# A change to a kernel

A Trainium2 kernel in raw Bass. Each change is traced through the code before it is run; then its result is given, and at the end why.

## The inputs

From the reference program:

~~~python
D_MODEL = 1024
BATCH = 1
SEQ = 4096
DEPTH = 1
D_MIX = D_MODEL
POOL_WIDTH = D_MIX // 2
RWKV_WIDTH = D_MIX - POOL_WIDTH
POOL_WINDOWS = (2, 4, 8, 16)
POOL_GROUPS = len(POOL_WINDOWS)
POOL_GROUP_DIM = POOL_WIDTH // POOL_GROUPS
RWKV_HEAD_DIM = 64
RWKV_HEADS = RWKV_WIDTH // RWKV_HEAD_DIM
DECAY_LORA = 64
ICLR_LORA = 64
GN_EPS = 64e-5
NORM_EPS = 1e-6
OFF_POOL_V = 0
OFF_POOL_G = OFF_POOL_V + POOL_WIDTH
OFF_R = OFF_POOL_G + POOL_WIDTH
OFF_K = OFF_R + RWKV_WIDTH
OFF_V = OFF_K + RWKV_WIDTH
OFF_WD = OFF_V + RWKV_WIDTH
OFF_AD = OFF_WD + DECAY_LORA
OFF_RG = OFF_AD + ICLR_LORA
D_IN_PROJ = OFF_RG + RWKV_WIDTH
SHIFT_COLS = OFF_RG - OFF_R
kernel_name = "hymba_pool_rwkv7_hybrid"
_drawn_inputs = setup_inputs
def setup_inputs(seed: int = 0) -> dict:
    key = jax.random.key(seed)
    ks = jax.random.split(key, 24)
    f = jnp.float32
    L = DEPTH
    nrm = lambda k, shp, sc: jax.random.normal(k, shp, f) * sc
    return {
        "x": jax.random.normal(ks[0], (BATCH, SEQ, D_MODEL), f),
        "c": jax.random.normal(ks[1], (BATCH, D_MODEL), f),
        "w_ada": nrm(ks[2], (L, D_MODEL, 3 * D_MODEL), D_MODEL ** -0.5),
        "b_ada": nrm(ks[3], (L, 3 * D_MODEL), 0.01),
        "norm_gain": 1.0 + nrm(ks[4], (L, D_MODEL), 0.05),
        "w_in": nrm(ks[5], (L, D_MODEL, D_IN_PROJ), D_MODEL ** -0.5),
        "pool_w": nrm(ks[6], (L, POOL_GROUPS, POOL_GROUP_DIM, POOL_GROUP_DIM), POOL_GROUP_DIM ** -0.5),
        "pool_scale": 1.0 + nrm(ks[7], (L, POOL_WIDTH), 0.1),
        "mu": jax.random.uniform(ks[8], (L, SHIFT_COLS), f),
        "w0": jax.random.uniform(ks[9], (L, RWKV_WIDTH), f, minval=-6.0, maxval=1.0),
        "w_lora_up": nrm(ks[10], (L, DECAY_LORA, RWKV_WIDTH), 0.1 * DECAY_LORA ** -0.5),
        "a0": nrm(ks[11], (L, RWKV_WIDTH), 0.1),
        "a_lora_up": nrm(ks[12], (L, ICLR_LORA, RWKV_WIDTH), 0.1 * ICLR_LORA ** -0.5),
        "k_k": 0.85 + nrm(ks[13], (L, RWKV_WIDTH), 0.05),
        "k_a": 1.0 + nrm(ks[14], (L, RWKV_WIDTH), 0.05),
        "r_k": nrm(ks[15], (L, RWKV_HEADS, RWKV_HEAD_DIM), 0.1),
        "lnx_w": 1.0 + nrm(ks[16], (L, RWKV_WIDTH), 0.05),
        "lnx_b": nrm(ks[17], (L, RWKV_WIDTH), 0.01),
        "w_out": nrm(ks[18], (L, D_MIX, D_MODEL), D_MIX ** -0.5),
        "final_gain": 1.0 + nrm(ks[19], (D_MODEL,), 0.05),
    }
def setup_inputs(seed=0):
    import zlib
    import numpy as np
    out = dict(_drawn_inputs(seed))
    spreads = {}
    factors = {'b_ada': 4.5, 'w_lora_up': 8.0, 'a0': 3.273, 'lnx_w': 3.616, 'lnx_b': 27.007}
    for name, (base, spread) in spreads.items():
        noise = np.random.default_rng([zlib.crc32(name.encode()), seed]).standard_normal(out[name].shape)
        drawn = base * np.exp(spread * noise) if base else spread * noise
        out[name] = __import__('jax').numpy.asarray(drawn.astype(out[name].dtype))
    for name, factor in factors.items():
        out[name] = (out[name] * factor).astype(out[name].dtype)
    return out
~~~

## The kernel

This version passes the check below. Parts that the changes do not touch are left out, as marked.

~~~python
from contextlib import ExitStack
import math
import concourse.bass as bass
from concourse import mybir
F32 = mybir.dt.float32
BF16 = mybir.dt.bfloat16
ALU = mybir.AluOpType
ACT = mybir.ActivationFunctionType
AX = mybir.AxisListType
P = 128
D = 1024
KT = D // P
SEQ = 4096
POOLW = 512
PT = POOLW // P
RW = 512
NP = RW // P
HD = 64
# ... lines 19 to 21 left out
EPS = 1e-6
GN_EPS = 64e-5
KK_EPS = 1e-12
# ... lines 25 to 29 left out
C = 64
NC = T2 // C
MIX = 13
POOL_COLS = 2 * POOLW
R_COLS = MIX * P + RW
# ... lines 35 to 41 left out
for _n, _k in (("b_ada", 24), ("norm_gain", 8), ("mu", 13), ("pool_scale", 4), ("w0", 4), ("a0", 4),
               ("k_k", 4), ("k_a", 4), ("r_k", 4), ("lnx_w", 4), ("lnx_b", 4), ("c", 8)):
# ... lines 44 to 46 left out
    def __init__(self, sem, per, start=0):
        self.sem, self.per, self.start = sem, per, start
# ... lines 49 to 53 left out
    def block(self, n):
        self.n, self.count = n, {}
# ... lines 56 to 61 left out
    def wait(self, signal, k, back=0):
        self.eng.wait_ge(signal.sem, signal.at(self.n, k - back * signal.per))
# ... lines 64 to 67 left out
def rows_of(view, n):
    if isinstance(n, int):
        return view[n]
    part = view[bass.ds(n, 1)]
    return part.rearrange("a p d -> (a p) d") if len(part.shape) == 3 else part.rearrange("a p j d -> (a p) j d")
def let_through(eng, gate):
    eng.sem_inc(gate, 1)
def wide(v):
    return v.unsqueeze(2).broadcast_to([P, NP, T2])
# ... lines 77 to 80 left out
def build(nc, A, out):
    h1 = nc.dram_tensor("h1_dram", (SEQ, D), F32, kind="Internal").ap()
    xt = nc.dram_tensor("xt_dram", (N2, P, KT, T2), F32, kind="Internal").ap()
    ctx = ExitStack()
    with ctx:
        def sb(name, shape, dt=F32, stack=ctx):
            return stack.enter_context(nc.sbuf_tensor(name, shape, dt))
        def sem(name, stack=ctx):
            return stack.enter_context(nc.semaphore(name))
        bank = [ctx.enter_context(nc.psum_tensor(f"bank{b}", [P, 512], F32)) for b in range(8)]
        w2 = sb("w2", [P, KT, R_COLS])
        wo2 = sb("wo2", [P, NP, D])
# ... lines 93 to 96 left out
        head_sum = sb("head_sum", [P, P])
        rk_sum = sb("rk_sum", [P, NP, P])
# ... lines 99 to 102 left out
        ones = sb("ones", [P, HD])
        restart = sb("restart", [P, NP * T2])
        fgain = sb("fgain", [P, D])
        gate_row = sb("gate_row", [P, D])
# ... lines 107 to 109 left out
        gsc = sb("gsc", [P, KT])
        sc = sb("sc", [P, 3, KT])
        omu = sb("omu", [P, MIX])
        negv = sb("negv", [P, 2, NP])
        oka = sb("oka", [P, NP])
        eps = sb("eps", [P, 3])
        def v(name, t=0, n=1):
            return vec[:, ROWS[name][0] + t:ROWS[name][0] + t + n]
        pass1 = ExitStack()
        w1 = sb("w1", [P, KT, POOL_COLS], stack=pass1)
        wo1 = sb("wo1", [P, PT, D], stack=pass1)
        poolw = sb("poolw", [P, PT, P], stack=pass1)
        w2_loaded = sem("w2_loaded")
        sp_gate = sem("sp_gate")
        pe_gate = sem("pe_gate")
# ... lines 125 to 137 stand in the diff
            x_in = sb("x_in", [P, 2, D], stack=st)
            xr = sb("xr", [P, 2, D], stack=st)
            junk = sb("junk", [P, D], BF16, stack=st)
            stat = sb("stat", [P, 3, 2], stack=st)
            xT = sb("xT", [P, KT, T1], stack=st)
            u = sb("u", [P, PT, HALO + T1], stack=st)
            gate = sb("gate", [P, PT, T1], stack=st)
            win_a = sb("win_a", [P, PT, HALO + T1], stack=st)
            win_b = sb("win_b", [P, PT, HALO + T1], stack=st)
            diff = sb("diff", [P, PT, T1], stack=st)
            yc = sb("yc", [P, PT, T1], stack=st)
# ... lines 149 to 163 left out
            xT_ready = Signal(sem("xT_ready", st), KT)
# ... lines 165 to 170 left out
            pool_ps = Signal(sem("pool_ps", st), 2)
            yc_ready = Signal(sem("yc_ready", st), 2)
            out_ps = Signal(sem("out_ps", st), 4)
            h_ready = Signal(sem("h_ready", st), 4)
            x_v = A["x"][0].rearrange("(n j p) d -> n p j d", p=P, j=2)
# ... lines 176 to 182 stand in the diff
                    def load_x(n):
                        let_through(sp, sp_gate)
                        sp.dma_start(x_in[:, :, :], rows_of(x_v, n)).then_inc(x_loaded, 16)
                    def load_residual(n):
                        let_through(sp, sp_gate)
                        for j in range(2):
                            sp.dma_start(xr[:, j], rows_of(x_t, 2 * n + j)).then_inc(xr_loaded[j], 16)
                    def store(n):
                        for j in range(2):
                            sp.wait_ge(h_ready.sem, h_ready.at(n, 2 * j + 2))
                            let_through(sp, sp_gate)
                            sp.dma_start(rows_of(h1_t, 2 * n + j), xr[:, j]).then_inc(h_stored[j], 16)
                    def store_xT(n):
                        sp.wait_ge(xT_ready.sem, xT_ready.at(n, KT))
                        let_through(sp, sp_gate)
                        for j in range(2):
                            sp.dma_start(rows_of(xt, 2 * n + j), xT[:, :, j * T2:(j + 1) * T2]).then_inc(xT_stored, 16)
                    def step(n, more):
                        if more:
                            sp.wait_ge(xT_ps.sem, xT_ps.at(n, 4))
# ... lines 203 to 205 left out
                        for j in range(2):
                            sp.wait_ge(h_stored[j], n * 16)
                        load_residual(n)
                    for name, (r0, k) in ROWS.items():
                        src = flat_in[name] if name in flat_in else A[name][0]
                        sp.dma_start(rows[r0:r0 + k, :], src.rearrange("(k p) -> k p", p=P)).then_inc(rows_in, 16)
# ... lines 212 to 220 stand in the diff
                    store_xT(0)
                    with sp.Fori(1, N1 - 1) as n:
                        step(n, True)
                    step(N1 - 1, False)
                    store(N1 - 1)
                    for j in range(2):
                        sp.wait_ge(h_stored[j], 16 * N1)
                    sp.wait_ge(xT_stored, 32 * N1)
                @block.tensor
                def _(pe):
                    s = Steps(pe, None)
                    def transposes(n, first=False):
                        s.block(n)
                        s.wait(xn_ready, 1)
                        if not first:
                            s.wait(gx_ready, PT, back=1)
                            s.wait(gate_ready, 2, back=1)
                        for b in range(4):
                            for q in range(4):
# ... lines 240 to 251 stand in the diff
                                last.then_inc(proj_ps.sem, 1)
                    def mix_groups(n, first=False):
                        s.block(n)
                        s.wait(diff_ready, PT)
                        if not first:
                            s.wait(yc_ready, 2, back=1)
                        for g in range(PT):
                            last = nc.tensor.matmul(bank[4 + g // 2][:, (g % 2) * T1:(g % 2 + 1) * T1], poolw[:, g, :],
                                                    diff[:, g, :], start=True, stop=True)
                            if g % 2:
                                last.then_inc(pool_ps.sem, 1)
                    def project_out(n, j, halves=(0, 1), first=False):
                        s.block(n)
                        s.wait(yc_ready, 2)
                        for h in halves:
# ... lines 267 to 269 left out
                                s.wait(h_ready, 3 + h, back=1)
                            for k in range(PT):
                                last = nc.tensor.matmul(bank[6 + h][:, :], yc[:, k, j * P:(j + 1) * P],
                                                        wo1[:, k, h * 512:(h + 1) * 512], start=(k == 0), stop=(k == PT - 1))
                            last.then_inc(out_ps.sem, 1)
# ... lines 275 to 280 stand in the diff
                        project_out(n - 1, 0, first=first)
                        project_out(n - 1, 1, halves=(0,))
                        if more:
                            transposes(n + 1)
                        project_out(n - 1, 1, halves=(1,))
# ... lines 286 to 313 stand in the diff
                    with pe.Fori(2, N1 - 1) as n:
                        run(n)
                    run(N1 - 1, more=False)
                    mix_groups(N1 - 1)
                    for j in range(2):
                        project_out(N1 - 1, j)
                @block.scalar
                def _(act):
                    s = Steps(act, norm_own)
                    nc.scalar.preload_act_table_set("natural_log_exp_and_others")
# ... lines 324 to 331 stand in the diff
                        act.dma_start(fgain[:, :], A["final_gain"].rearrange("(a n) -> a n", a=1).partition_broadcast(P)).then_inc(small_in, 16)
                        act.dma_start(poolw[:, :, :], A["pool_w"][0].rearrange("g i o -> i g o")).then_inc(small_in, 16)
                        act.dma_start(up[0:LORA, :], A["w_lora_up"][0]).then_inc(small_in, 16)
                        act.dma_start(up[LORA:P, :], A["a_lora_up"][0]).then_inc(small_in, 16)
                    def norm(n, first=False):
                        s.block(n)
                        act.wait_ge(x_loaded, n * 16 + 16)
                        for j in range(2):
                            s(nc.scalar.activation(junk[:, :], x_in[:, j, :], ACT.Square, accum_out=stat[:, 0, j:j + 1]))
                        s(nc.scalar.activation(stat[:, 1, :], stat[:, 0, :], ACT.Ln, scale=1.0 / D, bias=eps[:, 0:1]))
                        s(nc.scalar.activation(stat[:, 2, :], stat[:, 1, :], ACT.Exp, scale=-0.5))
# ... lines 343 to 352 stand in the diff
                        for b in range(4):
                            s.wait(xT_ps, b + 1)
                            for q in range(2):
# ... lines 356 to 361 stand in the diff
                            s(nc.scalar.activation(u[:, :, 0:HALO], ident[:, 0:PT * HALO].rearrange("p (g h) -> p g h", g=PT),
                                                   ACT.Copy, scale=0.0), halo_ready)
                        else:
                            s.wait(diff_ready, PT, back=1)
                            s(nc.scalar.activation(u[:, :, 0:HALO], u[:, :, T1:T1 + HALO], ACT.Copy), halo_ready)
                        for g in range(PT):
                            s.wait(proj_ps, g // 2 + 1)
                            s(nc.scalar.activation(u[:, g, HALO:], bank[g // 2][:, (g % 2) * T1:(g % 2 + 1) * T1], ACT.Copy), u_ready)
                        if not first:
                            s.wait(yc_ready, 2, back=1)
                        for g in range(PT):
                            s.wait(proj_ps, g // 2 + 3)
                            s(nc.scalar.activation(gate[:, g, :], bank[2 + g // 2][:, (g % 2) * T1:(g % 2 + 1) * T1], ACT.Exp,
                                                   scale=-1.0), gx_ready)
                    def sigmoid(n):
                        s.block(n)
                        s.wait(gclamp_ready, 1)
                        s(nc.scalar.activation(gate[:, :, :], gate[:, :, :], ACT.Ln, bias=1.0), gln_own)
                        s(nc.scalar.activation(gate[:, :, :], gate[:, :, :], ACT.Exp, scale=-1.0), gsig_ready)
# ... lines 381 to 391 left out
                def _(pool):
                    n = [0]
                    def link(ins):
                        n[0] += 1
                        ins.then_inc(pool_link, 1)
                        pool.wait_ge(pool_link, n[0])
                    def band(t, pattern, base, mult, op, fill):
                        link(nc.gpsimd.affine_select(out=t, in_=t, compare_op=op, fill=fill, base=base,
                                                     pattern=pattern, channel_multiplier=mult))
# ... lines 401 to 406 stand in the diff
                    link(nc.gpsimd.memset(head_sum[:, :], 0.0))
                    link(nc.gpsimd.memset(head_sum[0:HD, 0:HD], 1.0))
                    link(nc.gpsimd.memset(head_sum[HD:P, HD:P], 1.0))
                    link(nc.gpsimd.tensor_scalar(head_mean[:, :], head_sum[:, :], 1.0 / HD, None, ALU.mult))
                    link(nc.gpsimd.tensor_tensor(center[:, :], ident[:, :], head_mean[:, :], ALU.subtract))
                    link(nc.gpsimd.memset(gram_mask[:, :], 1.0))
# ... lines 413 to 416 left out
                    for w, m in ((1, pair_mask), *zip(LEVELS, level_mask)):
                        link(nc.gpsimd.memset(m[:, :], 1.0))
# ... lines 419 to 424 left out
                                band(g, [[-2 * w, HD // (2 * w)], [0, 2 * w]], -w, 1, ALU.is_ge, 0.0)
                                band(g, [[2 * w, HD // (2 * w)], [0, 2 * w]], 2 * w - 1, -1, ALU.is_ge, 0.0)
                        late = m[:, :].rearrange("p (b j) -> p b j", j=2 * w)
                        link(nc.gpsimd.memset(late[:, :, 0:1] if w == 1 else late[:, :, w:], 0.0))
# ... lines 429 to 437 stand in the diff
                            last = nc.gpsimd.memset(inv_cnt[:, g, t:t + 1], 1.0 / min(t + 1, w))
                    last.then_inc(cnt_ready, 1)
                    def windows(n, first=False):
                        s.block(n)
# ... lines 442 to 445 left out
                        for g in range(PT):
                            w = WIN[g]
                            s(nc.gpsimd.tensor_tensor(win[g][:, g:, w - 1:], src[:, g:, w - 1:], src[:, g:, w - 1 - w // 2:HALO + T1 - w // 2],
                                                      ALU.add), win_ready)
                            src = win[g]
                    windows(0, first=True)
                    for k in range(KT):
                        pool.wait_ge(gate_used, k + 1)
                        pool.dma_start(w2[:, k], w_in_v[:, k, POOL_COLS:]).then_inc(w2_loaded, 16)
# ... lines 455 to 458 left out
                def _(dve):
                    s = Steps(dve, None)
                    n_link = [0]
                    def link(ins):
                        n_link[0] += 1
                        ins.then_inc(dve_link, 1)
                        dve.wait_ge(dve_link, n_link[0])
                    dve.wait_ge(vec_ps, 1)
                    nc.vector.tensor_copy(vec[:, :], bank[5][:, 0:NROWS]).then_inc(vec_ok, 1)
                    dve.wait_ge(vec_ok, 1)
                    dve.wait_ge(consts, 1)
                    dve.wait_ge(sc_exp, 1)
# ... lines 471 to 493 stand in the diff
                                                         gate_row[:, h * 512:(h + 1) * 512], ALU.add))
                        dve.wait_ge(wo1_in, 16)
                        for k in range(PT):
                            ins = nc.vector.scalar_tensor_tensor(out=wo1[:, k, :], in0=wo1[:, k, :], scalar=v("pool_scale", k),
                                                                 in1=gate_row[:, :], op0=ALU.mult, op1=ALU.mult)
                            if k < PT - 1:
                                link(ins)
                        ins.then_inc(wo1_ok, 1)
                    def clamp(n):
                        s.block(n)
                        s.wait(gx_ready, PT)
                        s(nc.vector.tensor_scalar(gate[:, :, :], gate[:, :, :], LN_MAX, None, ALU.min), gclamp_ready)
                    def gates(n):
                        s.block(n)
                        s.wait(gsig_ready, 1)
                        for b in range(2):
                            g = gate[:, 2 * b:2 * b + 2, :].rearrange("p g t -> p (g t)")
                            s(nc.vector.tensor_tensor(g, bank[2 + b][:, :], g, ALU.mult), gate_ready)
                    def differences(n, first=False):
# ... lines 513 to 516 left out
                        for g in range(PT):
                            s.wait(win_ready, g + 1)
                            if first:
                                s(nc.vector.tensor_tensor(diff[:, g, 0:16], win[g][:, g, HALO:HALO + 16], inv_cnt[:, g, :], ALU.mult), diff_first)
                                s(nc.vector.tensor_tensor(diff[:, g, 0:16], diff[:, g, 0:16], u[:, g, HALO:HALO + 16], ALU.subtract), diff_first)
                            s(nc.vector.scalar_tensor_tensor(out=diff[:, g, lo:], in0=win[g][:, g, HALO + lo:], scalar=1.0 / WIN[g],
                                                             in1=u[:, g, HALO + lo:], op0=ALU.mult, op1=ALU.subtract), diff_ready)
                    def mixed(n):
                        s.block(n)
                        for b in range(2):
                            s.wait(pool_ps, b + 1)
                            s(nc.vector.tensor_tensor(yc[:, 2 * b:2 * b + 2, :].rearrange("p g t -> p (g t)"), bank[4 + b][:, :],
                                                      gate[:, 2 * b:2 * b + 2, :].rearrange("p g t -> p (g t)"), ALU.mult), yc_ready)
                    def residual(n, j):
# ... lines 531 to 533 left out
                        for h in range(2):
                            s.wait(out_ps, 2 * j + h + 1)
                            s(nc.vector.tensor_tensor(xr[:, j, h * 512:(h + 1) * 512], bank[6 + h][:, :],
                                                      xr[:, j, h * 512:(h + 1) * 512], ALU.add), h_ready)
# ... lines 538 to 551 left out
        with ExitStack() as st:
# ... lines 553 to 557 left out
            junk = new("junk2", [P, D], BF16)
            hstat = new("hstat", [P, 3])
            xT = [new(f"xT2{j}", [P, KT, T2]) for j in range(2)]
            mix = new("mix", [P, MIX, T2])
            prev = new("prev", [P, MIX, 1 + T2])
# ... lines 563 to 575 left out
            LA = [new(f"LA{e}", [P, NP, NC, 2, C]) for e in range(2)]
            BK = new("BK", [P, NP, NC, 2, C])
            SM = [[new(f"SM{j}{e}", [P, NP, 2, C]) for e in range(2)] for j in range(NC)]
            SV = [new(f"SV{e}", [P, NP, HD]) for e in range(2)]
            UV = [new(f"UV{e}", [P, NP, HD]) for e in range(2)]
            BT = [new(f"BT{e}", [P, NC, NP, HD]) for e in range(2)]
            AI = [new(f"AI{j}", [P, NP, HD]) for j in range(NC)]
            XX = [new(f"XX{j}", [P, 2, NP, HD]) for j in range(NC)]
            XV = [new(f"XV{j}", [P, NP, HD]) for j in range(NC)]
            R = new("R", [P, NP, HD])
            Vt = new("Vt", [P, NC, NP, HD])
            Y = new("Y", [P, NP, T2])
# ... lines 588 to 605 left out
            mix_in = signal("mix_in", MIX)
# ... lines 607 to 670 left out
            SLOTS = [(gr, q, k) for gr, (_, n, _) in enumerate(GROUPS) for q in range(n) for k in (0, KT // 2)]
# ... lines 672 to 682 left out
            with nc.Block() as block:
                @block.sync
                def _(sp):
                    def load_xT(n, par, first=False):
                        if not first:
                            sp.wait_ge(group_ps.sem, group_ps.at(n - 2, 5))
                            let_through(sp, sp_gate)
                        sp.dma_start(xT[par][:, :, :], rows_of(xt, n)).then_inc(xT_loaded[par], 16)
                    def store(n):
                        sp.wait_ge(out_ready.sem, out_ready.at(n, 1))
                        let_through(sp, sp_gate)
                        sp.dma_start(rows_of(out_t, n), hr[:, :]).then_inc(stored, 16)
                        sp.wait_ge(stored, n * 16 + 16)
                    def run(n, first, ahead, par):
                        if ahead == 2:
                            load_xT(n + 2, par)
                        if not first:
                            store(n - 1)
                            let_through(sp, sp_gate)
                        sp.dma_start(hr[:, :], rows_of(h1_t, n)).then_inc(h_loaded, 16)
                    load_xT(0, 0, True)
                    load_xT(1, 1, True)
                    sp.wait_ge(wo2_ready, 1)
                    each_block(sp, run)
                    store(N2 - 1)
                @block.tensor
                def _(pe):
# ... lines 710 to 712 left out
                    pe.wait_ge(w2_loaded, 16 * (KT + 1))
                    pe.wait_ge(zero_ready, 1)
                    def project(m, n, par, prologue=False):
                        gr, q, k0 = SLOTS[m]
                        t0, w, b = GROUPS[gr]
                        if q == 0 and k0 == 0:
                            if gr == 0:
                                pe.wait_ge(xT_loaded[par], (n - par) * 8 + 16)
                            elif gr > 1:
                                nx.wait(mix_ready, gr - 1)
                            elif not prologue:
                                s.wait(prep_ready, 1)
                        for k in range(k0, k0 + KT // 2):
                            last = nc.tensor.matmul(bank[b][:, q * P:(q + 1) * P], w2[:, k, (t0 + q) * P:(t0 + q + 1) * P], xT[par][:, k, :],
                                                    start=(k == 0), stop=(k == KT - 1))
                        if q == w - 1 and k0:
                            last.then_inc(group_ps.sem, 1)
                    def low_rank():
                        nx.wait(mix_ready, 1)
                        nx.wait(th_ready, 1)
                        for p in range(NP):
                            for i, (part, rhs) in enumerate(((slice(0, LORA), th[0:LORA, :]), (slice(LORA, P), mix[LORA:P, 12, :]))):
                                last = nc.tensor.matmul(bank[2 + i][:, p * P:(p + 1) * P], up[part, p * P:(p + 1) * P], rhs,
                                                        start=True, stop=True)
                                if p == NP - 1:
                                    last.then_inc(lora_ps.sem, 1)
                    def key_norm():
                        nx.wait(kk2_ready, 1)
                        nc.tensor.matmul(bank[4][:, :], head_sum[:, :], rn[:, :, :].rearrange(flat), start=True, stop=True)\
                            .then_inc(norm_ps.sem, 1)
                    def bonus_sum():
                        nx.wait(rk_ready, 1)
                        nx.wait(rg_ready, 1)
                        for p in range(NP):
                            last = nc.tensor.matmul(bank[1][:, p * P:(p + 1) * P], rk_sum[:, p], rk[:, p], start=True, stop=True)
                        last.then_inc(bonus_ps.sem, 1)
# ... lines 749 to 752 left out
                    def out_half(h):
                        pv.wait(y2_ready, 1)
                        for p in range(NP):
                            last = nc.tensor.matmul(bank[(4, 7)[h]][:, :], Y[:, p], wo2[:, p, h * 512:(h + 1) * 512],
                                                    start=(p == 0), stop=(p == NP - 1))
                        last.then_inc(out_ps.sem, 1)
                    def inverses(fill, other):
                        def heads(o, lhsT, rhs):
                            for p in range(NP):
                                for e in range(2):
                                    h = half(e)
                                    last = nc.tensor.matmul(o[h, p * HD:(p + 1) * HD], lhsT[h, p], rhs(h, p), start=True, stop=True)
                            return last
# ... lines 766 to 787 left out
                    def from_state(j):
# ... lines 789 to 795 left out
                        for p in range(NP):
                            for e in range(2):
                                last = nc.tensor.matmul(bank[5][half(e), p * HD:(p + 1) * HD], LA[e][:, p, j, 0], SV[e][:, p],
                                                        start=True, stop=True)
                        last.then_inc(r_ps.sem, 1)
                    def solve(j):
# ... lines 802 to 804 left out
                        for p in range(NP):
                            for e in range(2):
                                h = half(e)
                                last = nc.tensor.matmul(bank[5][h, 256 + p * HD:256 + (p + 1) * HD], XX[j][h, 1, p], R[h, p], start=True, stop=True)
                        last.then_inc(u_ps.sem, 1)
                    def state_and_output(j, first=False):
# ... lines 811 to 817 left out
                        for p in range(NP):
                            for e in range(2):
                                last = nc.tensor.matmul(bank[7][half(e), p * HD:(p + 1) * HD], BT[e][:, j, p], UV[e][:, p],
                                                        start=True, stop=True)
                        last.then_inc(s_ps.sem, 1)
                        if j:
                            s.wait(y_ready, j)
                        for p in range(NP):
                            for e in range(2):
                                o = bank[6][half(e), p * HD:(p + 1) * HD]
                                nc.tensor.matmul(o, UV[e][:, p], SM[j][e][:, p, 1], start=True, stop=False)
                                last = nc.tensor.matmul(o, SV[e][:, p], LA[e][:, p, j, 1], start=False, stop=True)
                        last.then_inc(y_ps.sem, 1)
                    def run(n, first, ahead, par):
# ... lines 832 to 836 left out
                        def fill(k=1):
                            for _ in range(k):
                                if ahead and m[0] < len(SLOTS):
                                    project(m[0], n + 1, 1 - par)
# ... lines 841 to 848 left out
                        for j in range(NC):
                            for p in range(NP):
                                for e in range(2):
                                    last = nc.tensor.matmul(bank[((2, 3), (4, 7))[j][e]][:, p * P:(p + 1) * P], BK[half(e), p, j].rearrange(flat),
                                                            LA[e][half(e), p, j].rearrange(flat), start=True, stop=True)
                                    if p == NP - 1:
                                        last.then_inc(gram_ps.sem, 1)
# ... lines 856 to 858 left out
                        for j in range(NC):
                            for p in range(NP):
                                for e in range(2):
                                    o = j * 256 + p * HD
                                    last = nc.tensor.matmul(bank[5][half(1 - e), o:o + HD], mix[:, 8 + p, j * C:(j + 1) * C],
                                                            center[:, half(e)], start=True, stop=True)
                        last.then_inc(vt_ps.sem, 1)
                        for e in range(2):
# ... lines 867 to 869 left out
                            for j in range(NC):
                                for p in range(NP):
                                    o = j * 256 + p * HD
                                    last = nc.tensor.transpose(bank[(6, 5)[e]][:, o:o + HD], BK[half(e), p, j].rearrange(flat),
                                                               ident[half(e), half(e)])
                            last.then_inc(bt_ps.sem, 1)
# ... lines 876 to 898 left out
                    for m in range(len(SLOTS)):
                        project(m, 0, 0, prologue=True)
# ... lines 901 to 909 left out
                def _(act):
# ... lines 911 to 914 left out
                    def take_group(n, gr):
# ... lines 916 to 918 left out
                        if gr == 3:
                            nx(nc.scalar.activation(rg[:, :, :].rearrange(flat), bank[b][:, :], ACT.Copy), rg_ready, hold=False)
                            return
                        for q in range(w):
                            src = bank[b][:, q * P:(q + 1) * P]
                            t = t0 + q
                            nx(nc.scalar.activation(prev[:, t, 1:], src, ACT.Copy, scale=v("mu", t)), mix_in, hold=False)
# ... lines 926 to 928 left out
                    def exp_low_rank(i):
                        hd.wait(lora_ps, i + 1)
                        for p in range(NP):
                            hd(nc.scalar.activation(sig[:, i, p], bank[2 + i][:, p * P:(p + 1) * P], ACT.Exp, scale=-1.0,
                                                    bias=negv[:, i, p:p + 1]), e_ready, hold=False)
# ... lines 934 to 937 left out
                    def key_scale():
                        hd.wait(norm_ps, 1)
                        hd(nc.scalar.activation(rn[:, :, :].rearrange(flat), bank[4][:, :], ACT.Ln, bias=eps[:, 1:2]))
# ... lines 941 to 947 left out
                    def group_scale():
                        pv.wait(var_ps, 1)
                        pv(nc.scalar.activation(rs[:, :, :].rearrange(flat), bank[6][:, :], ACT.Ln, bias=eps[:, 2:3]))
                        pv(nc.scalar.activation(rs[:, :, :], rs[:, :, :], ACT.Exp, scale=-0.5), rs_ready)
                    def residual_norm(n):
# ... lines 953 to 956 left out
                        fn(nc.scalar.activation(hstat[:, 1:2], hstat[:, 0:1], ACT.Ln, scale=1.0 / D, bias=eps[:, 0:1]))
                        fn(nc.scalar.activation(hstat[:, 2:3], hstat[:, 1:2], ACT.Exp, scale=-0.5), hn_ready)
                    def take_inverse(i):
                        for j in range(NC):
                            s.wait(xx_ps, NC * i + j + 1)
                            k = i // (LV - 1)
                            s(nc.scalar.activation(XX[j][:, k].rearrange(flat), bank[2 + j][:, 256 * k:256 * (k + 1)], ACT.Copy),
                              xx_ready, hold=False)
                    def take_u(j):
# ... lines 966 to 968 left out
                        s(nc.scalar.activation(UV[0][half(0), :, :].rearrange(flat), bank[5][half(0), 256:512], ACT.Copy), act_half, hold=False)
                        s(nc.scalar.activation(UV[1][half(1), :, :].rearrange(flat), bank[5][half(1), 256:512], ACT.Copy), u_ready)
                    def take_y(j):
                        s.wait(y_ps, j + 1)
                        s(nc.scalar.activation(Y[:, :, j * C:(j + 1) * C], bank[6][:, 0:256].rearrange("p (a b) -> p a b", b=C),
                                               ACT.Copy), y_ready)
                    def run(n, first, ahead, par):
# ... lines 976 to 981 left out
                        s(nc.scalar.activation(Vt[:, :, :, :].rearrange("p j a b -> p (j a b)"), bank[5][:, :], ACT.Copy), v_ready)
                        for b in range(2):
                            s.wait(bt_ps, b + 1)
                            s(nc.scalar.activation(BT[b][:, :, :, :].rearrange("p j a b -> p (j a b)"), bank[(6, 5)[b]][:, :], ACT.Copy), bt_ready)
# ... lines 986 to 1013 left out
                        for i, t in enumerate((SV, UV)):
                            for e in range(2):
                                o = half(1 - e)
                                s(nc.scalar.activation(t[e][o], Vt[o, 1], ACT.Copy), v1_ready, hold=False)
# ... lines 1018 to 1053 left out
                def _(pool):
                    s = Steps(pool, pool_own)
                    hd = Steps(pool, head_pool)
                    def copy(to, of, one):
                        return nc.gpsimd.tensor_tensor(to, of, one, ALU.mult)
                    def ones_of(part):
                        return ones[part, :].unsqueeze(1).broadcast_to([HD, NP, HD])
                    def head(n):
                        hd.block(n)
                        hd.wait(kk_ready, 1)
                        hd(nc.gpsimd.tensor_tensor(rn[:, :, :], kk[:, :, :], kk[:, :, :], ALU.mult), kk2_ready)
# ... lines 1065 to 1068 left out
                        for e in range(2):
                            h = half(e)
                            hd(nc.gpsimd.tensor_tensor(BK[h, :, :, 1 - e], chunks(k2[h]), chunks(egi[h]), ALU.mult),
                               kt_ready if e else head_pool)
                        hd.end("pool head")
                    def run(n, first, ahead, par):
                        s.block(n)
                        s.wait(mix_ready, 4)
                        s(copy(prev[:, :, 0:1], prev[:, :, T2:T2 + 1], ones[:, 0:MIX].unsqueeze(2)), carry_ready)
# ... lines 1078 to 1100 left out
                def _(dve):
# ... lines 1102 to 1106 left out
                    def shift(n, i):
# ... lines 1108 to 1112 left out
                        for q in range(w):
                            t = t0 + q
                            ins = nc.vector.scalar_tensor_tensor(out=mix[:, t], in0=bank[b][:, q * P:(q + 1) * P], scalar=omu[:, t:t + 1],
                                                                 in1=prev[:, t, 0:T2], op0=ALU.mult, op1=ALU.add)
                            if q == w - 1:
                                nx(ins, mix_ready)
                    def tanh():
# ... lines 1120 to 1122 left out
                        hd(nc.vector.tensor_scalar(th[0:LORA, :], th[0:LORA, :], 2.0, -1.0, ALU.mult, ALU.add), th_ready)
                    def key():
                        hd(nc.vector.tensor_tensor(kk[:, :, :], mix[:, 4:8, :], wide(v("k_k", 0, NP)), ALU.mult), kk_ready)
# ... lines 1126 to 1128 left out
                    def decay_sum():
                        hd.wait(sig_ready, 1)
                        hd(nc.vector.tensor_tensor_scan(G[:, :, :].rearrange(flat), restart[:, :], sig[:, 0].rearrange(flat), 0.0,
                                                        ALU.mult, ALU.add), G_ready)
                    def new_key():
                        hd.wait(sig_ready, 2)
                        for p in range(NP):
                            hd(nc.vector.tensor_scalar(t2[:, p], sig[:, 1, p], v("k_a", p), oka[:, p:p + 1], ALU.mult, ALU.add), hold=(p == NP - 1))
                        hd(nc.vector.tensor_tensor(k2[:, :, :], mix[:, 4:8, :], t2[:, :, :], ALU.mult), k2_ready)
                        hd(nc.vector.tensor_tensor(rk[:, :, :], mix[:, 0:4, :], k2[:, :, :], ALU.mult), rk_ready)
                    def replaced_key():
                        hd.wait(rn_ready, 1)
                        hd(nc.vector.tensor_tensor(kk[:, :, :], kk[:, :, :], rn[:, :, :], ALU.mult))
# ... lines 1142 to 1267 left out
                    dve.wait_ge(w2_loaded, 16 * (KT + 1))
                    for t in range(NP):
                        nc.vector.tensor_tensor(wo2[:, t, :], wo2[:, t, :], gate_row[:, :], ALU.mult).then_inc(set_link, 1)
# ... lines 1271 to 1308 left out
~~~

## The check

Each version is built for the chip and then run in the instruction-level simulator with its race detector on. The run must end, and the outputs must be finite and agree with the reference within bounds. A version can fail by a data race, a semaphore race, a deadlock, NaN or inf, wrong values, a read of memory that it has not written, or a refusal by the build. The simulator fills memory that was never written with NaN and refuses most reads of bytes that still belong to an earlier tile.

## Change 1, to the kernel above

~~~diff
--- before.py
+++ after.py
@@ -125,13 +125,14 @@
         w_in_v = A["w_in"][0].rearrange("(k p) n -> p k n", p=P)
         w_out_v = A["w_out"][0].rearrange("(k p) n -> p k n", p=P)
         with pass1 as st:
-            rows_in, w1_in, wo1_in, small_in = sem("rows_in", st), sem("w1_in", st), sem("wo1_in", st), sem("small_in", st)
+            rows_in, wo1_in, small_in = sem("rows_in", st), sem("wo1_in", st), sem("small_in", st)
+            w1_in = [sem(f"w1_in{k}", st) for k in range(KT)]
             ada_in = [sem(f"ada_in{k}", st) for k in range(KT)]
             ada_gate_in = [sem(f"ada_gate_in{k}", st) for k in range(KT)]
             ada_used, gate_used = sem("ada_used", st), sem("gate_used", st)
             consts, vec_ps, vec_ok = sem("consts", st), sem("vec_ps", st), sem("vec_ok", st)
             sc_exp, sc_ok, gsc_ok, wo1_ok = sem("sc_exp", st), sem("sc_ok", st), sem("gsc_ok", st), sem("wo1_ok", st)
-            mrow_ok, mod_ps = sem("mrow_ok", st), sem("mod_ps", st)
+            consts2, gate_ps, mod_ps = sem("consts2", st), sem("gate_ps", st), sem("mod_ps", st)
             mod_ok, dve_link, pool_link = sem("mod_ok", st), sem("dve_link", st), sem("pool_link", st)
             ada = A["w_ada"][0].rearrange("(k p) n -> p k n", p=P)
             flat_in = {"r_k": A["r_k"][0].rearrange("h d -> (h d)"), "c": A["c"][0]}
@@ -176,7 +177,8 @@
             x_t = A["x"][0].rearrange("(m p) d -> m p d", p=P)
             h1_t = h1.rearrange("(m p) d -> m p d", p=P)
             win = [win_a, win_b, win_a, win_b]
-            mrow = [t[:, :, :].rearrange("p g t -> p (g t)") for t in (gate, diff)]
+            ada_sum = xr[:, :, :].rearrange("p j d -> p (j d)")
+            gate_sum = yc[:, :, :].rearrange("p g t -> p (g t)")
             with nc.Block() as block:
                 @block.sync
                 def _(sp):
@@ -212,9 +214,9 @@
                     load_x(0)
                     for k in range(KT):
                         sp.dma_start(w2[:, k, 0:2 * D], ada[:, k, 0:2 * D]).then_inc(ada_in[k], 16)
+                    sp.wait_ge(mod_ps, 1)
                     load_residual(0)
                     for k in range(KT):
-                        sp.wait_ge(ada_used, k + 1)
                         sp.dma_start(w2[:, k, 0:D], ada[:, k, 2 * D:3 * D]).then_inc(ada_gate_in[k], 16)
                     sp.wait_ge(xT_ps.sem, xT_ps.at(0, 4))
                     load_x(1)
@@ -240,12 +242,15 @@
                                 k, j = 2 * b + q // 2, q % 2
                                 last = nc.tensor.transpose(bank[b][:, q * P:(q + 1) * P], x_in[:, j, k * P:(k + 1) * P], ident[:, :])
                             last.then_inc(xT_ps.sem, 1)
-                    def project(n, part):
-                        s.block(n)
-                        if part == 0:
+                    def project(n, part, first=False):
+                        s.block(n)
+                        if part == 0 and not first:
                             s.wait(xT_ready, KT)
                         for t in range(part * PT, (part + 1) * PT):
                             for k in range(KT):
+                                if first and t == 0:
+                                    s.wait(xT_ready, k + 1)
+                                    pe.wait_ge(w1_in[k], 16)
                                 last = nc.tensor.matmul(bank[t // 2][:, (t % 2) * T1:(t % 2 + 1) * T1], w1[:, k, t * P:(t + 1) * P],
                                                         xT[:, k, :], start=(k == 0), stop=(k == KT - 1))
                             if t % 2:
@@ -275,6 +280,12 @@
                     def run(n, first=False, more=True):
                         project(n, 0)
                         mix_groups(n - 1, first)
+                        if first:
+                            pe.wait_ge(gate_used, KT)
+                            for h in range(2):
+                                last = nc.tensor.matmul(bank[6 + h][:, :], ones[:, 0:1].broadcast_to([P, P]), gate_sum[:, h * 512:(h + 1) * 512],
+                                                        start=True, stop=True)
+                            last.then_inc(gate_ps, 1)
                         project(n, 1)
                         if first:
                             pe.wait_ge(wo1_ok, 1)
@@ -286,28 +297,13 @@
                     pe.wait_ge(rows_in, 16 * len(ROWS))
                     pe.wait_ge(consts, 1)
                     nc.tensor.transpose(bank[5][:, 0:NROWS], rows[0:NROWS, :], ident[0:NROWS, 0:NROWS]).then_inc(vec_ps, 1)
-                    pe.wait_ge(sc_ok, 1)
-                    for k in range(KT):
-                        pe.wait_ge(ada_in[k], 16)
-                        for q in range(4):
-                            last = nc.tensor.matmul(bank[4 + q][0:1, :], sc[:, 2, k:k + 1], w2[:, k, q * 512:(q + 1) * 512],
-                                                    start=(k == 0), stop=(k == KT - 1))
-                        last.then_inc(ada_used, 1)
                     transposes(0, first=True)
-                    pe.wait_ge(mrow_ok, 4)
+                    pe.wait_ge(ada_used, KT)
                     for j in range(16):
-                        last = nc.tensor.matmul(bank[5][:, j:j + 1], mrow[j // 8][0:1, (j % 8) * P:(j % 8 + 1) * P], ones[0:1, 0:1],
-                                                start=True, stop=True)
+                        last = nc.tensor.matmul(bank[5][:, j:j + 1], ada_sum[:, j * P:(j + 1) * P], ones[:, 0:1], start=True, stop=True)
                     last.then_inc(mod_ps, 1)
-                    pe.wait_ge(w1_in, 16 * KT)
-                    project(0, 0)
+                    project(0, 0, first=True)
                     project(0, 1)
-                    for k in range(KT):
-                        pe.wait_ge(ada_gate_in[k], 16)
-                        for h in range(2):
-                            last = nc.tensor.matmul(bank[6 + h][:, :], sc[:, 2, k:k + 1].broadcast_to([P, P]),
-                                                    w2[:, k, h * 512:(h + 1) * 512], start=(k == 0), stop=(k == KT - 1))
-                        last.then_inc(gate_used, 1)
                     transposes(1)
                     pe.wait_ge(small_in, 80)
                     run(1, first=True)
@@ -324,8 +320,6 @@
                     act.wait_ge(vec_ok, 1)
                     nc.scalar.activation(sc[:, 0, :], v("c", 0, 8), ACT.Exp, scale=-1.0).then_inc(sc_exp, 1)
                     act.wait_ge(consts, 1)
-                    for k in range(KT):
-                        act.dma_start(w1[:, k, :], w_in_v[:, k, 0:POOL_COLS]).then_inc(w1_in, 16)
                     def late_loads():
                         act.dma_start(wo1[:, :, :], w_out_v[:, 0:PT, :]).then_inc(wo1_in, 16)
                         act.dma_start(gate_row[:, :], A["b_ada"][:, 2 * D:3 * D].partition_broadcast(P)).then_inc(small_in, 16)
@@ -343,10 +337,9 @@
                         s(nc.scalar.activation(x_in[:, 0, :], x_in[:, 0, :], ACT.Copy, scale=stat[:, 2, 0:1]))
                         s(nc.scalar.activation(x_in[:, 1, :], x_in[:, 1, :], ACT.Copy, scale=stat[:, 2, 1:2]), xn_ready)
                         if first:
-                            late_loads()
-                            act.wait_ge(ada_used, KT)
-                            for q in range(2):
-                                nc.scalar.activation(mrow[1][0:1, q * 512:(q + 1) * 512], bank[6 + q][0:1, :], ACT.Copy).then_inc(mrow_ok, 1)
+                            act.wait_ge(ada_in[KT - 3], 16)
+                            for k in range(KT):
+                                act.dma_start(w1[:, k, :], w_in_v[:, k, 0:POOL_COLS]).then_inc(w1_in[k], 16)
                             act.wait_ge(gsc_ok, 1)
                         else:
                             act.wait_ge(xT_stored, n * 32)
@@ -356,6 +349,8 @@
                                 k = 2 * b + q
                                 s(nc.scalar.activation(xT[:, k, :], bank[b][:, q * T1:(q + 1) * T1], ACT.Identity,
                                                        scale=gsc[:, k:k + 1], bias=mod[:, k:k + 1]), xT_ready, hold=False)
+                        if first:
+                            late_loads()
                     def evacuate(n, first=False):
                         s.block(n)
                         if first:
@@ -401,6 +396,10 @@
                     link(nc.gpsimd.memset(ident[:, :], 0.0))
                     band(ident[:, :], [[-1, P]], 0, 1, ALU.not_equal, 1.0)
                     link(nc.gpsimd.memset(ones[:, :], 1.0))
+                    for j, e in enumerate((EPS, KK_EPS, GN_EPS)):
+                        link(nc.gpsimd.memset(eps[:, j:j + 1], e))
+                    nc.gpsimd.memset(eps[:, 0:1], EPS).then_inc(consts, 1)
+                    pool.wait_ge(mod_ok, 1)
                     link(nc.gpsimd.memset(ident64[:, :], 0.0))
                     band(ident64[:, :], [[-1, HD]], 0, 1, ALU.not_equal, 1.0)
                     band(ident64[:, :], [[-1, HD]], -HD, 1, ALU.not_equal, 1.0)
@@ -429,9 +428,7 @@
                         link(nc.gpsimd.tensor_tensor(m[:, :], m[:, :], ident64[:, :], ALU.add))
                     link(nc.gpsimd.memset(restart[:, :], 1.0))
                     link(nc.gpsimd.memset(restart[:, :].rearrange("p (c t) -> p c t", t=C)[:, :, 0:1], 0.0))
-                    for j, e in enumerate((EPS, KK_EPS, GN_EPS)):
-                        link(nc.gpsimd.memset(eps[:, j:j + 1], e))
-                    nc.gpsimd.memset(eps[:, 0:1], EPS).then_inc(consts, 1)
+                    nc.gpsimd.memset(restart[:, 0:1], 0.0).then_inc(consts2, 1)
                     s = Steps(pool, win_own)
                     for g, w in enumerate(WIN):
                         for t in range(16):
@@ -471,23 +468,34 @@
                     link(nc.vector.tensor_scalar_add(sc[:, 0, :], sc[:, 0, :], 1.0))
                     link(nc.vector.reciprocal(sc[:, 1, :], sc[:, 0, :]))
                     nc.vector.tensor_tensor(sc[:, 2, :], sc[:, 1, :], v("c", 0, 8), ALU.mult).then_inc(sc_ok, 1)
-                    link(nc.vector.tensor_scalar(omu[:, :], v("mu", 0, MIX), -1.0, 1.0, ALU.mult, ALU.add))
-                    link(nc.vector.tensor_scalar(negv[:, 0, :], v("w0", 0, NP), -1.0, None, ALU.mult))
-                    link(nc.vector.tensor_scalar(negv[:, 1, :], v("a0", 0, NP), -1.0, None, ALU.mult))
-                    link(nc.vector.tensor_scalar(oka[:, :], v("k_a", 0, NP), -1.0, 1.0, ALU.mult, ALU.add))
-                    for p in range(NP):
-                        link(nc.vector.tensor_scalar(rk_sum[:, p], head_sum[:, :], v("r_k", p), None, ALU.mult))
-                    dve.wait_ge(ada_used, KT)
-                    for q in range(2):
-                        nc.vector.tensor_copy(mrow[0][0:1, q * 512:(q + 1) * 512], bank[4 + q][0:1, :]).then_inc(mrow_ok, 1)
+                    def weigh(to, loaded, cols, used):
+                        for k in range(KT):
+                            dve.wait_ge(loaded[k], 16)
+                            w = w2[:, k, 0:cols]
+                            if k:
+                                dve.wait_ge(used, k)
+                                nc.vector.scalar_tensor_tensor(out=to, in0=w, scalar=sc[:, 2, k:k + 1], in1=to, op0=ALU.mult,
+                                                               op1=ALU.add).then_inc(used, 1)
+                            else:
+                                nc.vector.tensor_scalar(to, w, sc[:, 2, k:k + 1], None, ALU.mult).then_inc(used, 1)
+                    dve.wait_ge(sc_ok, 1)
+                    weigh(ada_sum, ada_in, 2 * D, ada_used)
                     dve.wait_ge(mod_ps, 1)
                     nc.vector.tensor_tensor(mod[:, :], bank[5][:, 0:16], v("b_ada", 0, 16), ALU.add).then_inc(mod_ok, 1)
                     dve.wait_ge(mod_ok, 1)
                     link(nc.vector.tensor_scalar_add(gsc[:, :], mod[:, 8:16], 1.0))
                     nc.vector.tensor_tensor(gsc[:, :], gsc[:, :], v("norm_gain", 0, KT), ALU.mult).then_inc(gsc_ok, 1)
+                    link(nc.vector.tensor_scalar(omu[:, :], v("mu", 0, MIX), -1.0, 1.0, ALU.mult, ALU.add))
+                    link(nc.vector.tensor_scalar(negv[:, 0, :], v("w0", 0, NP), -1.0, None, ALU.mult))
+                    link(nc.vector.tensor_scalar(negv[:, 1, :], v("a0", 0, NP), -1.0, None, ALU.mult))
+                    link(nc.vector.tensor_scalar(oka[:, :], v("k_a", 0, NP), -1.0, 1.0, ALU.mult, ALU.add))
+                    dve.wait_ge(consts2, 1)
+                    for p in range(NP):
+                        link(nc.vector.tensor_scalar(rk_sum[:, p], head_sum[:, :], v("r_k", p), None, ALU.mult))
                     dve.wait_ge(cnt_ready, 1)
                     def out_weights():
-                        dve.wait_ge(gate_used, KT)
+                        weigh(gate_sum, ada_gate_in, D, gate_used)
+                        dve.wait_ge(gate_ps, 1)
                         dve.wait_ge(small_in, 80)
                         for h in range(2):
                             link(nc.vector.tensor_tensor(gate_row[:, h * 512:(h + 1) * 512], bank[6 + h][:, :],
~~~

### Trace

1. Hunks in order.
- Semaphores: `w1_in` becomes eight; `mrow_ok` goes; `consts2` and `gate_ps` are new.
- `mrow` goes; `ada_sum` views `xr` and `gate_sum` views `yc`.
- SP waits `mod_ps` before `load_residual(0)`, and the `ada_used` wait per k goes.
- PE `project` gets `first`, with waits per k on `xT_ready` and `w1_in[k]`, writing banks 0 and 1.
- PE `run(1)` sums `gate_sum` into banks 6 and 7 and increments `gate_ps`.
- PE loses both matrix-vector loops over w_ada; 16 column sums of `ada_sum` go to bank 5.
- ACT moves the w1 DMAs into `norm(0)`, behind `ada_in[KT - 3]`, drops its mrow copies and moves `late_loads()` to the end.
- Pool sets `eps` and `consts` early, waits `mod_ok`, and later increments `consts2`.
- DVE gets `weigh`, moves the small constants after `gsc_ok`, and waits `consts2` before `rk_sum`.

2. Shapes of the new views. `xr` is [128, 2, 1024], so `ada_sum` is [128, 2048], equal to `w2[:, k, 0:2048]`; R_COLS is 13*128+512 = 2176, so the slice fits. `yc` is [128, 4, T1]. T1 is 256, since two T1 slices fill a 512-column bank, so `gate_sum` is [128, 1024] = D. Both fit.

3. Is the algebra the same? `c` and w_ada are both split `(k p)`. DVE forms sum over k of w2[p,k,:]*sc[p,2,k], and PE then sums over p. For the mod columns, lhsT is a [128,128] slice of `ada_sum` and rhs is `ones[:, 0:1]`, giving out[m,0] = column sum of j*128+m. For the gate, lhsT is ones broadcast to [128,128], giving the same sum in every partition. Values agree. Each of the 16 matmuls has start=True, which clears bits and leaves data, and none accumulates afterwards.

4. `weigh` by hand. k=0: wait `ada_in[0]`, `tensor_scalar` writes `to`, used=1. k=1: wait `ada_in[1]` and used>=1, `scalar_tensor_tensor` with out and in1 the identical pattern. k=7: wait used>=7, then used becomes 8. The same-engine read-after-write is held by semaphore each time, and `dve.wait_ge(sc_ok, 1)` covers the scalar. All operands are SBUF tensors starting at partition 0, so the quadrant hazard of the vector engine page does not arise.

5. Can SP overwrite w2 or `xr` too soon? PE increments `mod_ps` after waiting `ada_used` 8, so all eight DVE reads of w2 and the PE reads of `ada_sum` are over. SP waits `mod_ps`, then loads `xr` and w2[:, k, 0:D]. Pool's later load of w2[:, k] waits `gate_used` k+1, now incremented by the DVE read itself. Ordered.

6. Could the start-up chain lock? Pool issues ident, ones, eps, `consts`, then waits `mod_ok`. PE transposes vec after `consts`; DVE gets vec_ps, consts and sc_exp; ACT issues sc_exp after vec_ok. DVE weighs after SP's ada loads, which precede SP's new wait. PE runs `transposes(0)` after ACT's norm, fed by `load_x(0)`, also earlier on SP. Then come `mod_ps`, `mod_ok` and `gsc_ok`. ACT's wait on `ada_in[5]` depends only on SP. DVE's `consts2` wait follows `mod_ok`, so Pool is already released. No cycle appears.

7. Early `consts`: who relied on what now comes later? The printed reader is `rk_sum`, which reads `head_sum` and now sits behind `consts2`; the head_sum memsets are linked before it. `inv_cnt` keeps `cnt_ready`. The masks and `center` are used in the second pass. Closed for the printed readers.

8. `project(0, 0, first=True)` against ACT. `transposes(0)` puts k=2b+q//2 in bank b: bank 0 holds k=0 in columns 0:256 and k=1 in 256:512. ACT evacuates with `xT[:, k, :] <- bank[b][:, q * T1:(q + 1) * T1]`, one xT_ready increment per k. Before the change PE waited `s.wait(xT_ready, KT)`, so all four banks were drained before any projection matmul.
Now for t=0, k=0 PE waits `xT_ready` 1 and `w1_in[0]` 16, then issues a matmul to `bank[t // 2][:, 0:256]`, that is bank 0.

9. At xT_ready=1, is ACT finished with bank 0? No. Its next activation is b=0, q=1, reading bank 0 columns 256:512 and only then making xT_ready 2. The matmul for k=0 needs just 1. `w1_in[0]` is raised by a DMA issued before these activations, so it cannot order the matmul after the k=1 read. Nothing else stands between them: `gsc_ok` precedes both.
The bytes are disjoint, so no value is overwritten in place, but the PSUM page of the Trainium skill states that TensorE writing and ScalarE reading the same bank and quadrant at once raises `PSUM_COLLISION`, disjoint columns included, and that guarding must be by bank. Both instructions span all 128 partitions. The w1 transfers start at `ada_in[5]`, before the last ada chunks are weighed, so `w1_in[0]` is likely already in when xT_ready becomes 1, and the overlap is then real.

10. Later trips: k=1 waits xT_ready 2, after the last ACT read of bank 0, so it is clear of bank 0. k=2..7 write bank 0 while ACT reads banks 1 to 3: different banks. t=1 follows all eight waits, and t=2 writes bank 1 after that. Only the k=0 matmul is exposed.

11. Remaining places. Banks 6 and 7 in `run(1)`: the gate matmuls precede `wo1_ok`, which DVE raises after reading both banks, and project_out(0, 0) waits it. For `gate_sum` in `yc`, DVE waits `gate_ps` before going on; whether `out_weights` precedes `mixed(0)` lies in omitted lines 538 to 551. PE's small_in wait of 80 matches five loads of 16. Moving `late_loads` after the xT copies feeds PE's `small_in` wait before `run(1)` and DVE's `small_in` and `wo1_in` waits in `out_weights`, and creates no cycle in the printed lines.

12. Weighing: the buffer reuse and start-up chain hold as printed. The unordered pair in bank 0, PE's k=0 matmul against ACT's k=1 read, is present on every schedule as a missing order, and is met at the start of block 0. The forecast is a reported PSUM bank conflict; the main doubt is whether the detector judges by bytes only.

Verdict before the run: it fails with a data race (chance of passing: 20 in 100).

### Result

The version failed with a data race.

~~~text
PsumBankConflict: PSUM bank conflict (core 0): PE WRITE(bank0) and the earlier Activation READ(bank0) both use PSUM bank 0, partitions 0-31, and nothing orders them: the earlier instruction is Activation instruction #17 and engine PE is only synchronized with Activation instructions through #16.
Prior Instruction I-744 : ACT Activation out=[dt.float32@xT_set+256:[[2048, 128], [1, 256]]] in=[dt.float32@bank0_set+256:[[512, 128], [1, 256]], dt.float32@mod_set+1:[[16, 128], [1, 1]], dt.float32@gsc_set+1:[[8, 128], [1, 1]], 0] func=ActivationFunctionType.Identity  update:S[xT_ready]++1
Current Instruction I-231 :  PE Matmult wait:S[w1_in0]>=16 out=[dt.float32@bank0_set:[[512, 128], [1, 256]]] in=[dt.float32@xT_set:[[2048, 128], [1, 256]], dt.float32@w1_set:[[8192, 128], [1, 128]]] start_tensor_calc=True stop_tensor_calc=False tile_size=(128, 128) tile_position=(0, 0) 
~~~

## Trying a fix

Step 9 found this fault: Activation instruction #17 is the k=1 copy, reading `bank0` at offset 256 into `xT` at +256, while PE's k=0 Matmult, released at `xT_ready` 1, is synchronized only through #16. The first wait must count both bank 0 reads, hence 2.

~~~diff
--- before.py
+++ after.py
@@ -250,5 +250,5 @@
                             for k in range(KT):
                                 if first and t == 0:
-                                    s.wait(xT_ready, k + 1)
+                                    s.wait(xT_ready, max(k + 1, 2))
                                     pe.wait_ge(w1_in[k], 16)
                                 last = nc.tensor.matmul(bank[t // 2][:, (t % 2) * T1:(t % 2 + 1) * T1], w1[:, k, t * P:(t + 1) * P],
~~~

The k=0 matmul now waits for both ACT reads of bank 0; k=2 to 7 keep their own counts while ACT reads banks 1 to 3. ACT makes both increments without needing projection results, so the higher count adds no cycle. The remaining risk is a hidden second fault, likely in the order of `out_weights` against the first differences and `mixed(0)` within omitted lines 538 to 551. Chance of passing: 84 in 100.

The patched version passed the check.

The pass confirms the cure: both ACT reads of bank 0 now precede the first projection matmul, on the simulator only, as the patched version was not run on a chip. The patch gives up just the overlap of that matmul with the second read; the waits for k = 1 to 7 are unchanged. The forecast's risk about lines 538 to 551 was a guess at left-out lines, and the run reported no fault there.

## Why change 1 failed

The deciding rule is on the PSUM page of the Trainium skill: two engines must be ordered by bank and quadrant, not by address. Before the change, `s.wait(xT_ready, KT)` kept every projection matmul of block 0 behind all eight ACT reads. A chip would be harmed whenever the two accesses overlap, with mostly wrong data for the reader. The overlap on a chip was not run.

The trace in hindsight. The forecast before the first run was right, and steps 9 and 10 decided it; both hold. The result settles step 12's doubt: between two engines in PSUM the checker judges by bank and partitions, not by bytes. The pass of the patched version also shows no fault reported in the start-up chain, the early `consts` or the reuse of `xr` and `yc`. Step 7 covered only printed readers, step 11 left the order of `out_weights` and `mixed(0)` to omitted lines, and step 9's "likely already in" about `w1_in[0]` was a guess about timing.

To carry over. When one wait for all evacuations is split into a wait per slice, count how many slices each PSUM bank holds, and let no matmul write that bank, in the quadrants that the other engine reads, until the count covers the last of those reads, even where the columns differ.
